# A change to a kernel

A Trainium2 kernel in Tile. Each change is traced through the code before it is run; then its result is given, and at the end why.

## The inputs

From the reference program:

~~~python
D_MODEL = 1024
BATCH = 1
SEQ = 1024
DEPTH = 1
ATT_HEADS = 8
ATT_HEAD_DIM = D_MODEL // ATT_HEADS // 2
ATT_V_DIM = 2 * ATT_HEAD_DIM
ATT_WIDTH = ATT_HEADS * ATT_V_DIM
Q_BLOCK = 128
SSM_WIDTH = D_MODEL // 2
SSM_GROUP = 16
SSM_GROUPS = SSM_WIDTH // SSM_GROUP
SSM_STATE = 64
DT_MIN = 1e-3
DT_MAX = 1e-1
N_BRANCHES = 2
SPLIT_SIZES = [ATT_WIDTH] * 4 + [SSM_WIDTH] * 2 + [D_MODEL] * N_BRANCHES
IN_WIDTH = sum(SPLIT_SIZES)
EPS = 1e-5
kernel_name = 'hybrid_diffattn_s5_gated_block'
_first_inputs = setup_inputs
_narrow_inputs = setup_inputs
~~~

The reference program's inputs, by name, type and shape:

~~~text
x: float32 [1, 1024, 1024]
norm_g: float32 [1, 1024]
w_in: float32 [1, 1024, 7168]
lambda_q1: float32 [1, 64]
lambda_k1: float32 [1, 64]
lambda_q2: float32 [1, 64]
lambda_k2: float32 [1, 64]
subln_g: float32 [1, 128]
w_o_att: float32 [1, 1024, 1024]
ssm_lambda_re: float32 [1, 32, 64]
ssm_lambda_im: float32 [1, 32, 64]
ssm_log_dt: float32 [1, 32]
ssm_b_re: float32 [1, 32, 64, 16]
ssm_b_im: float32 [1, 32, 64, 16]
ssm_c_re: float32 [1, 32, 16, 64]
ssm_c_im: float32 [1, 32, 16, 64]
ssm_d: float32 [1, 32, 16]
w_glu: float32 [1, 512, 512]
b_glu: float32 [1, 512]
w_o_ssm: float32 [1, 512, 1024]
w_out: float32 [1, 1024, 1024]
final_g: float32 [1024]
~~~

## The kernel

This version passes the check below. Parts that the changes do not touch are left out, as marked.

~~~python
import math
from contextlib import ExitStack
import concourse.bass as bass
import concourse.tile as tile
from concourse import mybir
from concourse._compat import with_exitstack
from concourse.masks import make_identity
F32 = mybir.dt.float32
F32R = mybir.dt.float32r
I32 = mybir.dt.int32
AF = mybir.ActivationFunctionType
ALU = mybir.AluOpType
PSUM = bass.MemoryType.PSUM
BIG = 3.0e38
EPS = 1e-5
@with_exitstack
def kernel_body(
    ctx: ExitStack,
    tc: tile.TileContext,
    x: bass.AP,
    norm_g: bass.AP,
    w_in: bass.AP,
# ... lines 23 to 43 left out
):
    nc = tc.nc
    dbg = dbg or {}
    stop = dbg.get("stop", 99)
    D = x.shape[2]
    S = x.shape[1]
    H = 8
    NT = S // 128
# ... lines 52 to 55 left out
    def dump(name, ap):
        if name in dbg:
            nc.sync.dma_start(out=dbg[name], in_=ap)
    const = ctx.enter_context(tc.tile_pool(name="const", bufs=1))
    wst = ctx.enter_context(tc.tile_pool(name="wst", bufs=2))
    psP = ctx.enter_context(tc.tile_pool(name="psP", bufs=2, space=PSUM))
    pctx = ExitStack()
    psS = pctx.enter_context(tc.tile_pool(name="psS", bufs=3, space=PSUM))
    psT = pctx.enter_context(tc.tile_pool(name="psT", bufs=2, space=PSUM))
    psO = pctx.enter_context(tc.tile_pool(name="psO", bufs=1, space=PSUM))
    atp = ctx.enter_context(tc.tile_pool(name="atp", bufs=1, side="right"))
    drm = ctx.enter_context(tc.tile_pool(name="drm", bufs=1, space=bass.MemoryType.DRAM))
    def a4(name, shape=(128, S), dt=F32):
        return atp.tile(list(shape), dt, tag="a4", name=name, bufs=8)
    hctx = ExitStack()
    htp = hctx.enter_context(tc.tile_pool(name="htp", bufs=1, side="right"))
    ident = const.tile([128, 128], F32, name="ident")
    make_identity(nc, ident)
    mhalf = const.tile([128, 4], F32, name="mhalf")
    nc.gpsimd.memset(mhalf, -0.5)
    def rsqrt(dst, m):
        nc.gpsimd.tensor_tensor(out=dst, in0=m, in1=mhalf[:, 0:dst.shape[-1]], op=ALU.pow)
    def exp_exact(base, dst, src, n):
        def tl(k, dt=F32):
            a = base[:, 32 * "xnrpai".index(k):32 * "xnrpai".index(k) + n]
            return a if dt == F32 else a.bitcast(dt)
        v = nc.vector
        xs = tl("x")
# ... lines 84 to 86 left out
        MAG = 12582912.0
# ... lines 88 to 120 left out
    gcol = const.tile([128, 1], F32, name="gcol")
    gp = const.tile([128, 1], F32, name="gp")
    neglam = const.tile([128, 1], F32, name="neglam")
    hTh = htp.tile([128, 8, S], F32R, name="hTh")
    hTl = htp.tile([128, 8, S], F32R, name="hTl")
    raw0 = {}
    warm = const.tile([128, 1], F32, name="warm")
# ... lines 128 to 132 left out
    def raw(k):
        rpools.append(rpools.pop(0))
        return rpools[-1].tile([128, 8, 128], F32, name="wr", bufs=1).rearrange("p k c -> p (k c)").rearrange("p (k c) -> p k c", k=k)
    def wpool():
        wcount[0] += 1
        return wpools[wcount[0] % len(wpools)]
    def load_w0(wap, c0, K=8):
        wr = raw(8)[:, :K]
        nc.sync.dma_start(out=wr, in_=wap[:, c0:c0 + 128].rearrange("(k p) c -> p k c", p=128))
        return wr
    def load_w(wap, c0, K=8, tiles=None, wr=None):
        wp = wpool()
        wh, wl = tiles or (wp.tile([128, 8, 128], F32R, name="wh"), wp.tile([128, 8, 128], F32R, name="wl"))
        wh, wl = wh[:, :K], wl[:, :K]
        if wr is None:
            wr = load_w0(wap, c0, K)
        nc.scalar.activation(out=wh, in_=wr, func=AF.Copy)
        nc.gpsimd.tensor_tensor(out=wl, in0=wr, in1=wh.bitcast(F32), op=ALU.subtract)
        return wh, wl
    v = nc.vector
    gp_ = nc.gpsimd
    class Fill:
        def __init__(self):
            self.units = []
            self.gen = None
        def add(self, load, halves, K=8, rhs=lambda: (hTh, hTl)):
            self.units.append([load, halves, K, rhs, 0, None])
        def load(self, j, s):
            if j < len(self.units):
                u = self.units[j]
                while u[4] <= s:
                    u[5] = u[0](u[4], u[5])
                    u[4] += 1
        def run(self):
            j = 0
            while True:
# ... lines 169 to 174 left out
                for n, (q, b, done) in enumerate(halves):
                    ps = psP.tile([128, 512], F32, tag="P", name="pp")
                    wh, wl = w[q] if isinstance(w, list) else w
                    sl = slice(b * 512, (b + 1) * 512)
                    for k in range(K):
# ... lines 180 to 187 left out
        def __call__(self, n=10 ** 9):
            if self.gen is None:
                self.gen = self.run()
            for _ in range(n):
                if not next(self.gen):
                    return
    F = Fill()
    def unit(c0, done, halves=(0, 1), load=None):
        def ld(s, wr):
            return load_w(w_in2, c0, wr=wr) if s else load_w0(w_in2, c0)
        F.add(load or ld, [(0, b, done) for b in halves])
    def hs_(b):
        return slice(b * 512, (b + 1) * 512)
    ga = []
    def ga_unit(m):
        t = []
        def done(b, ps):
            if b == 0:
                t.append(a4("ga"))
            nc.scalar.activation(out=t[0][:, hs_(b)], in_=ps, func=AF.Tanh, scale=0.5)
            if b == 1:
                ga.append(t[0])
        unit(5120 + m * 128, done)
    uTs = {}
    def u_unit(m, al):
        def done(b, ps):
            if b == 0:
                uTs[m] = al("uT")
            nc.scalar.activation(out=uTs[m][:, hs_(b)], in_=ps, func=AF.Copy)
        unit(4096 + m * 128, done)
    def tt(eng, o, a, b, op):
        eng.tensor_tensor(out=o, in0=a, in1=b, op=op)
    SG = const.tile([128, 1], F32, name="SG")
    v.memset(SG[0:64], 1.0)
    v.memset(SG[64:128], -1.0)
    PR = const.tile([128, 32, 9], F32, name="PR")
    PI = const.tile([128, 32, 9], F32, name="PI")
    r8 = const.tile([128, 32], F32, name="r8")
    cr = const.tile([128, 32], F32, name="cr")
    ci = const.tile([128, 32], F32, name="ci")
    FC = const.tile([128, 32, 16], F32, name="FC")
    FS = const.tile([128, 32, 16], F32, name="FS")
    GC = const.tile([128, 32, 8], F32, name="GC")
    GS = const.tile([128, 32, 8], F32, name="GS")
    def params():
        s1, s2 = a4("scr"), a4("scr")
        at = [256]
        def st(n=32):
            at[0] += n
            return s2[:, at[0] - n:at[0]]
        def blk(k):
            t = s1[:, 256 * k:256 * k + 256] if k < 4 else s2[:, 0:256]
            return t.rearrange("p (a b) -> p a b", b=32)
        A, AL, NN, HS, HC = (blk(k) for k in range(5))
# ... lines 242 to 265 left out
        pt = psT.tile([128, 4, 128], F32, tag="T", name="ptl")
# ... lines 267 to 280 left out
        MAG = 12582912.0
        C1, C2 = 6.28125, 0.0019340515136718750
        C3 = 2.0 * math.pi - C1 - C2
        IT = 1.0 / (2.0 * math.pi)
# ... lines 285 to 294 left out
        for k in range(8):
            f = 1.0 if k == 0 else float(2 ** (k + 2))
            v.tensor_scalar(out=A[:, k, :], in0=thi, scalar1=f, scalar2=None, op0=ALU.mult)
            yield
# ... lines 299 to 314 left out
        SN = NN
# ... lines 316 to 329 left out
        CO = HC
# ... lines 331 to 364 left out
        tt(v, PI[:, :, 1], mag, SN[:, 0, :], ALU.mult)
        yield
        for k in range(2, 9):
            tt(v, t1, PR[:, :, k - 1], PR[:, :, 1], ALU.mult)
            yield
            tt(v, t2, PI[:, :, k - 1], PI[:, :, 1], ALU.mult)
            yield
            tt(v, PR[:, :, k], t1, t2, ALU.subtract)
            yield
            tt(v, t1, PR[:, :, k - 1], PI[:, :, 1], ALU.mult)
            yield
            tt(v, t2, PI[:, :, k - 1], PR[:, :, 1], ALU.mult)
            yield
            tt(v, PI[:, :, k], t1, t2, ALU.add)
            yield
        tt(v, r8, mag, mag, ALU.mult)
        yield
        for _ in range(2):
            tt(v, r8, r8, r8, ALU.mult)
            yield
        v.tensor_scalar(out=nre, in0=PR[:, :, 1], scalar1=-1.0, scalar2=None, op0=ALU.add)
        yield
        tt(v, t1, lre, lre, ALU.mult)
        yield
        tt(v, t2, lim, lim, ALU.mult)
        yield
        tt(v, t1, t1, t2, ALU.add)
        yield
        v.reciprocal(out=rden, in_=t1)
        yield
        tt(v, t1, nre, lre, ALU.mult)
        yield
        tt(v, t2, PI[:, :, 1], lim, ALU.mult)
        yield
        tt(v, t1, t1, t2, ALU.add)
        yield
        tt(v, cr, t1, rden, ALU.mult)
        yield
        tt(v, t1, PI[:, :, 1], lre, ALU.mult)
        yield
        tt(v, t2, nre, lim, ALU.mult)
        yield
        tt(v, t1, t1, t2, ALU.subtract)
        yield
        tt(v, ci, t1, rden, ALU.mult)
        yield
        v.tensor_scalar(out=ci, in0=ci, scalar1=SG, scalar2=-1.0, op0=ALU.mult, op1=ALU.mult)
        yield
    aD = drm.tile([H, 128, S], F32, name="aD")
    with ExitStack() as hs:
        ctx.enter_context(tc.manual_schedule(engines={getattr(mybir.EngineType, n) for n in ['PE', 'DVE']}))
        mctx0 = tc.manual_schedule(engines={mybir.EngineType.Activation, mybir.EngineType.Pool})
        mctx0.__enter__()
        hp = hs.enter_context(tc.tile_pool(name="hp", bufs=1))
        tn = hs.enter_context(tc.tile_pool(name="tn", bufs=3))
        E = hp.tile([128, S], F32, name="E")
        QL0 = hp.tile([128, S], F32R, name="QL0")
        QL1 = a4("QL1", dt=F32R)
        Q0 = hp.tile([128, S], F32R, name="QH0")
        Q1 = hp.tile([128, S], F32R, name="QH1")
        sz = hp.tile([128, S], F32, name="sz")
        vT = hp.tile([128, S], F32, name="vT")
        lo, hi = slice(0, 64), slice(64, 128)
        def d4(name, shape=(128, S), dt=F32):
            return hp.tile(list(shape), dt, tag="d4", name=name, bufs=4)
        hd = [dict() for _ in range(H + 1)]
        def z_unit(h):
            d = hd[h]
            def done(b, ps):
                sl = hs_(b)
                nc.scalar.activation(out=sz[:, sl], in_=ps, func=AF.Tanh, scale=0.5)
                nc.vector.scalar_tensor_tensor(out=sz[:, sl], in0=sz[:, sl], scalar=1.0, in1=ps, op0=ALU.add, op1=ALU.mult)
            unit(3072 + h * 128, done)
        def v_unit(h, **kw):
            d = hd[h]
            def done(b, ps):
                nc.scalar.activation(out=vT[:, hs_(b)], in_=ps, func=AF.Copy)
            unit(2048 + h * 128, done, **kw)
        def v_tr(h, b):
            d = hd[h]
            if b == 0:
                d["vh"] = hp.tile([128, 8, 128], F32R, name="vh")
                d["vl"] = hp.tile([128, 8, 128], F32R, name="vl")
            if True:
                pt = psT.tile([128, 4, 128], F32, tag="T", name="ptv")
                for j in range(4):
                    nc.tensor.transpose(pt[:, j, :], vT[:, (4 * b + j) * 128:(4 * b + j + 1) * 128], ident)
                s4 = slice(4 * b, 4 * b + 4)
                nc.scalar.activation(out=d["vh"][:, s4, :], in_=pt, func=AF.Copy)
                nc.vector.tensor_tensor(out=d["vl"][:, s4, :], in0=pt, in1=d["vh"][:, s4, :].bitcast(F32), op=ALU.subtract)
        def k_unit(h, **kw):
            d = hd[h]
            def done(b, ps):
                if b == 0:
                    d["K0"] = hp.tile([128, S], F32R, name="K0", bufs=2)
                    d["K1"] = hp.tile([128, S], F32R, name="K1", bufs=2)
                sl, K0, K1 = hs_(b), d["K0"], d["K1"]
                nc.scalar.activation(out=K0[lo, sl], in_=ps[lo], func=AF.Copy)
                nc.scalar.activation(out=K1[hi, sl], in_=ps[hi], func=AF.Copy)
                nc.vector.tensor_tensor(out=K0[hi, sl], in0=ps[lo], in1=K0[lo, sl].bitcast(F32), op=ALU.subtract)
                nc.vector.tensor_tensor(out=K1[lo, sl], in0=ps[hi], in1=K1[hi, sl].bitcast(F32), op=ALU.subtract)
            unit(1024 + h * 128, done, **kw)
        def q_unit(h, **kw):
            d = hd[h]
            def done(b, ps):
                sl = hs_(b)
                nc.scalar.activation(out=Q0[lo, sl], in_=ps[lo], func=AF.Copy, scale=-0.125 * 2 ** (h + 1))
                nc.sync.dma_start(out=Q0[hi, sl].bitcast(F32), in_=Q0[lo, sl].bitcast(F32))
                nc.scalar.activation(out=Q1[hi, sl], in_=ps[hi], func=AF.Copy, scale=-0.125 * 2 ** (h + 1))
                nc.sync.dma_start(out=Q1[lo, sl].bitcast(F32), in_=Q1[hi, sl].bitcast(F32))
                nc.vector.scalar_tensor_tensor(out=QL0[lo, sl], in0=ps[lo], scalar=-0.125 * 2 ** (h + 1), in1=Q0[lo, sl].bitcast(F32), op0=ALU.mult, op1=ALU.subtract)
                nc.vector.scalar_tensor_tensor(out=QL1[hi, sl], in0=ps[hi], scalar=-0.125 * 2 ** (h + 1), in1=Q1[hi, sl].bitcast(F32), op0=ALU.mult, op1=ALU.subtract)
            unit(h * 128, done, **kw)
        def stage_a(h, i, c):
            d = hd[h]
            K = (i + 1) * 128
            qs = slice(i * 128, (i + 1) * 128)
            if i % 4 == 0 and c == 0:
                d["zz"] = d.get("zz", []) + [tn.tile([128, 4], F32, name="zz4")]
            QH, QL, KK = ((Q0, QL0, d["K0"]), (Q1, QL1, d["K1"]))[c]
            t = hp.tile([128, S], F32, name=f"t{c}", bufs=2 - c)
            mns = []
            for k0 in range(0, K, 512):
                k1 = min(K, k0 + 512)
                ps = psS.tile([128, 512], F32, tag="S", name="ps")[:, 0:k1 - k0]
                nc.tensor.matmul(ps, QH[:, qs], KK[:, k0:k1], start=True, stop=False)
                nc.tensor.matmul(ps, QL[:, qs], KK[:, k0:k1], start=False, stop=True)
                mn = tn.tile([128, 1], F32, name=f"mn{c}")
                nc.vector.tensor_tensor_reduce(out=t[:, k0:k1], in0=ps, in1=E[:, S - K + k0:S - K + k1], op0=ALU.add, op1=ALU.min,
                                               scale=0.5 ** (h + 1), scalar=mns[0] if mns else BIG, accum_out=mn)
                mns.append(mn)
            mn = mns[-1]
            z = d["zz"][i // 4][:, i % 4:i % 4 + 1] if c == 0 else tn.tile([128, 1], F32, name="z1")
            nc.scalar.activation(out=t[:, :K], in_=t[:, :K], func=AF.Exp, scale=-1.0, bias=mn, accum_out=z)
            if c == 0:
                d["a", i] = t, z
                return
            d["c", i] = zip(d.pop(("a", i)), (t, z))
        def stage_c(h, i):
            d = hd[h]
            K = (i + 1) * 128
            P, Z = d.pop(("c", i))
            rz = tn.tile([128, 1], F32, name="rz")
            nc.vector.reciprocal(out=rz, in_=Z[1])
            cf = tn.tile([128, 1], F32, name="cf")
            nc.vector.scalar_tensor_tensor(out=cf, in0=Z[0], scalar=neglam, in1=rz, op0=ALU.mult, op1=ALU.mult)
            nc.vector.scalar_tensor_tensor(out=P[0][:, :K], in0=P[1][:, :K], scalar=cf, in1=P[0][:, :K], op0=ALU.mult, op1=ALU.add)
            d["pd", i] = P[0]
        def stage_b(h, i):
            d = hd[h]
            pd = d.pop(("pd", i))
            if i % 2 == 0:
                al = d4 if i % 4 == 0 else a4
                d["dT"] = [tuple(al(n, (128, 4, 2, 128), F32R) for n in ("dTh", "dTl")) for b in range(1 + i // 4)]
            for b in range((i + 4) // 4):
                n = min(4, i + 1 - 4 * b)
                pt = psT.tile([128, 4, 128], F32, tag="T", name="ptd")
                for k in range(n):
                    kk = 4 * b + k
                    nc.tensor.transpose(pt[:, k, :], pd[:, kk * 128:(kk + 1) * 128], ident)
                dTh, dTl = (t[:, 0:n, i % 2, :] for t in d["dT"][b])
                nc.scalar.activation(out=dTh, in_=pt[:, :n, :], func=AF.Copy)
                nc.vector.tensor_tensor(out=dTl, in0=pt[:, :n, :], in1=dTh.bitcast(F32), op=ALU.subtract)
        def stage_v(h, i):
            d = hd[h]
            if i % 2 == 1:
                p = i // 2
                if p % 2 == 0:
                    d["po"] = psO.tile([128, 4, 128], F32, tag="O", name="po")
                po = d["po"]
                c0 = 2 * (p % 2)
                for kk in range(i + 1):
                    j0 = 0 if kk < i else 1
                    dTh, dTl = (t[:, kk % 4, j0:2, :] for t in d["dT"][kk // 4])
                    o = po[:, c0 + j0:c0 + 2, :]
                    nc.tensor.matmul(o, d["vh"][:, kk, :], dTh, start=(kk == 0), stop=False)
                    nc.tensor.matmul(o, d["vl"][:, kk, :], dTh, start=False, stop=False)
                    nc.tensor.matmul(o, d["vh"][:, kk, :], dTl, start=False, stop=(kk == i))
        def stage_o(h, g):
            d = hd[h]
            os_ = hp.tile([128, 4, 128], F32, name="os")
            nc.scalar.activation(out=os_, in_=d["po"], func=AF.Copy)
            d["os"] = os_
        def stage_o1(h, g):
            d = hd[h]
            os_ = d["os"]
            pt = psT.tile([128, 4, 128], F32, tag="T", name="pto")
            for j in range(4):
                nc.tensor.transpose(pt[:, j, :], os_[:, j, :], ident)
            on = hp.tile([128, 4, 128], F32, name="on")
            nc.scalar.activation(out=on, in_=pt, func=AF.Copy)
            ss4 = tn.tile([128, 4], F32, name="ss4")
            for j in range(4):
                nc.scalar.activation(out=os_[:, j, :], in_=pt[:, j, :], func=AF.Square, accum_out=ss4[:, j:j + 1])
            d["o1"] = ss4, on
        def stage_o2(h, g):
            d = hd[h]
            ss4, on = d["o1"]
            zz4 = d["zz"][g]
            m4 = tn.tile([128, 4], F32, name="m4")
            v.scalar_tensor_tensor(out=m4, in0=zz4, scalar=EPS, in1=zz4, op0=ALU.mult, op1=ALU.mult)
            v.scalar_tensor_tensor(out=m4, in0=ss4, scalar=1.0 / 128, in1=m4, op0=ALU.mult, op1=ALU.add)
            r4 = tn.tile([128, 4], F32, name="r4")
            rsqrt(r4, m4)
            for j in range(4):
                nc.gpsimd.tensor_scalar(out=on[:, j, :], in0=on[:, j, :], scalar1=r4[:, j:j + 1], scalar2=None, op0=ALU.mult)
            d["on"] = on
        def stage_o3(h, g):
            d = hd[h]
            on = d["on"]
            pt = psT.tile([128, 4, 128], F32, tag="T", name="ptn")
            for j in range(4):
                nc.tensor.transpose(pt[:, j, :], on[:, j, :], ident)
            sl = hs_(g)
            if g == 0:
                d["aT"] = a4("aT")
            nc.vector.scalar_tensor_tensor(out=d["aT"][:, sl], in0=pt.rearrange("p a b -> p (a b)"), scalar=gp, in1=sz[:, sl],
                                           op0=ALU.mult, op1=ALU.mult)
            nc.sync.dma_start(out=aD[h, :, sl], in_=d["aT"][:, sl])
        pre = [d4(n, (128, 8, 128), F32R) for n in ("dTh", "dTl")]
        w0 = {}
        def first(n, fn, c0, tiles=None):
            def load(s, wr):
                if n not in w0:
                    if not s:
                        return raw0[n]
                    w0[n] = load_w(w_in2, c0, tiles=tiles, wr=wr)
                return w0[n]
            return load
        l0 = [(k_unit, first("k", k_unit, 1024)), (q_unit, first("q", q_unit, 0)), (v_unit, first("v", v_unit, 2048, pre))]
        for b in range(2):
            for fn, load in l0:
                fn(0, halves=(b,), load=load)
        z_unit(0)
        for h in range(H):
            if h + 1 < H:
                k_unit(h + 1)
                v_unit(h + 1)
            else:
                ga_unit(0)
                ga_unit(1)
            if h > 0:
                z_unit(h)
            if h + 1 < H:
                q_unit(h + 1)
        u_unit(0, lambda n: vT)
        ga_unit(2)
        ga_unit(3)
        NX = dict(xn=0)
        g1 = a4("g1")[0:1]
        par = params()
        xt_al = [lambda: d4("xt")] * 4 + [lambda: hp.tile([128, S], F32, tag="K0", name="xt", bufs=2), lambda: hp.tile([128, S], F32, tag="K1", name="xt", bufs=2), lambda: hp.tile([128, S], F32, tag="vl", name="xt"), lambda: hp.tile([128, S], F32, tag="vh", name="xt")]
        nc.scalar.dma_start(out=g1, in_=norm_g)
        xts = []
        for s in range(NT):
            xt = xt_al[s]()
            nc.sync.dma_start(out=xt, in_=x2[s * 128:(s + 1) * 128, :])
            xts.append(xt)
            if s in (3, 5, 7):
                n, c0 = {3: ("k", 1024), 5: ("q", 0), 7: ("v", 2048)}[s]
                raw0[n] = a4("wr0", (128, 8, 128))
                nc.sync.dma_start(out=raw0[n], in_=w_in2[:, c0:c0 + 128].rearrange("(k p) c -> p k c", p=128))
        next(par)
        ones = tn.tile([1, 128], F32, name="ones", bufs=1)
        v.memset(ones, 1.0)
        G = hp.tile([128, S], F32, tag="t1", name="G")
        def L(n):
            for _ in range(n):
                if next(par, "lam") == "lam":
                    L.left = 0
                    return
        def X_a(s):
            ss = tn.tile([128, 1], F32, name="xss")
            nc.scalar.activation(out=vT, in_=xts[s], func=AF.Square, scale=1.0 / math.sqrt(D), accum_out=ss)
            if s in ():
                nc.gpsimd.tensor_tensor(out=xn, in0=xts[s], in1=G, op=ALU.mult)
            nc.gpsimd.tensor_scalar(out=ss, in0=ss, scalar1=EPS, scalar2=None, op0=ALU.add)
            rs = tn.tile([128, 1], F32, name="xrs")
            rsqrt(rs, ss)
            if s in ():
                nc.gpsimd.tensor_scalar(out=xn, in0=xn, scalar1=rs, scalar2=None, op0=ALU.mult)
            NX[s] = rs
        def X_b(s):
            rs = NX[s]
            xn = sz if s % 3 == 2 else hp.tile([128, S], F32, tag="t0", name="xn", bufs=2)
            NX[s] = xn,
            if s not in ():
                v.scalar_tensor_tensor(out=xn, in0=xts[s], scalar=rs, in1=G, op0=ALU.mult, op1=ALU.mult)
        def X_c(s, qs=(0, 1)):
            xn = NX[s][0]
            sl = slice(s * 128, (s + 1) * 128)
            for q in qs:
                kq = slice(4 * q, 4 * q + 4)
                pt = psS.tile([128, 4, 128], F32, tag="S", name="ptx")
                for k in range(4):
                    nc.tensor.transpose(pt[:, k, :], xn[:, (4 * q + k) * 128:(4 * q + k + 1) * 128], ident)
                nc.scalar.activation(out=hTh[:, kq, sl], in_=pt, func=AF.Copy)
                v.tensor_tensor(out=hTl[:, kq, sl], in0=pt, in1=hTh[:, kq, sl].bitcast(F32), op=ALU.subtract)
        X_a(0)
        X_a(1)
        X_a(2)
        nc.gpsimd.iota(E, pattern=[[-1, S]], base=S - 128, channel_multiplier=1, allow_small_or_imprecise_dtypes=True)
        nc.gpsimd.affine_select(out=E, in_=E, pattern=[[-1, S]], base=S - 128, channel_multiplier=1, compare_op=ALU.is_ge, fill=BIG)
        for b in range(2):
            pg = psS.tile([128, 512], F32, tag="S", name="pg")
            nc.tensor.matmul(pg, ones, g1[:, b * 512:b * 512 + 512], start=True, stop=True)
            v.tensor_copy(out=G[:, b * 512:b * 512 + 512], in_=pg)
        X_b(0)
        X_b(1)
        X_a(3)
        X_b(2)
        X_c(0)
        F.load(0, 1)
        X_c(1)
        X_b(3)
        X_c(2)
        X_a(4)
        X_c(3)
        F(4)
        X_b(4)
        X_a(5)
        F.load(1, 1)
        X_a(6)
        nc.gpsimd.memset(QL0[64:128].bitcast(F32), 0.0)
        F(8)
        X_b(5)
        L(5)
        X_c(4)
        F(8)
        X_a(7)
        X_b(6)
        L(4)
        X_c(5)
        F.load(2, 1)
        nc.gpsimd.memset(QL1[0:64].bitcast(F32), 0.0)
        F(12)
        X_c(6)
        X_b(7)
        L(7)
        F(12)
        X_c(7)
        F(28)
        L(99)
        mctx0.__exit__(None, None, None)
        CF = lambda t,i,p: (2 if p in (0,1) else 0) if t>=4 else 0
        def P_(t, p):
            i = t % 8
            cost = 0
            n = CF(t, i, p)
            while cost < n:
                cost += next(par, 99) or 1
        for t in range(8 * H + 4):
            h, i = divmod(t, 8)
            if t == 8 * H + 1:
                BSX = a4("BSX", (128, 2, 32, 16))
                for k, (a, b) in enumerate(((ssm_b_re, ssm_b_im), (ssm_b_im, ssm_b_re))):
                    nc.scalar.dma_start(out=BSX[0:64, k], in_=a[0].rearrange("g p h -> p g h"))
                    nc.scalar.dma_start(out=BSX[64:128, k], in_=b[0].rearrange("g p h -> p g h"))
                cre = ssm_c_re[0].rearrange("g h p -> (g h) p")
                cim = ssm_c_im[0].rearrange("g h p -> (g h) p")
                cn = a4("cn", (128, 2, 4, 2, 64))[:, 0]
                nc.scalar.dma_start(out=cn[:, :, 0, :], in_=cre.rearrange("(t r) p -> r t p", r=128))
                nc.scalar.dma_start(out=cn[:, :, 1, :], in_=cim.rearrange("(t r) p -> r t p", r=128))
            h1, i1 = divmod(t - 1, 8)
            if t < 8 * H:
                stage_a(h, i, 0)
            P_(t, 0)
            F(8 if h == 0 else 6)
            if t < 8 * H:
                stage_a(h, i, 1)
            P_(t, 1)
            F(8 if h == 0 else 6)
            if 1 <= t <= 8 * H:
                stage_b(h1, i1)
            if i == 6:
                stage_o2(h, 0)
            if i == 2 and h > 0:
                stage_o2(h - 1, 1)
            P_(t, 2)
            F(8 if h == 0 else 6)
            if t < 8 * H:
                stage_c(h, i)
            if (i == 1 and 0 < h < H) or t == 0:
                v_tr(h, 0)
            P_(t, 3)
            F(9 if h == 0 else 6)
            if (i == 1 and 0 < h < H) or t == 3:
                v_tr(h, 1)
            if 1 <= t <= 8 * H:
                stage_v(h1, i1)
                if i1 in (3, 7):
                    stage_o(h1, i1 // 4)
            if i == 1 and h > 0:
                stage_o1(h - 1, 1)
            if i == 5:
                stage_o1(h, 0)
            if i == 7:
                stage_o3(h, 0)
# ... lines 763 to 768 left out
    mp = mctx.enter_context(tc.tile_pool(name="mp", bufs=1))
    def m4(name, shape=(128, S), dt=F32):
        return mp.tile(list(shape), dt, tag="m4", name=name, bufs=4)
    def u4(name, shape=(128, S), dt=F32):
        return mp.tile(list(shape), dt, tag="u4", name=name, bufs=3)
    sctx = ExitStack()
    sp = sctx.enter_context(tc.tile_pool(name="sp", bufs=1))
    ps5 = sctx.enter_context(tc.tile_pool(name="ps5", bufs=1, space=PSUM))
    btags = {"ptc": "W", "ptW": "W", "pk": "K", "ptU": "U", "px": "X", "py": "Y", "pty": "Y", "ptu0": "W", "ptu1": "U"}
    def bank(name):
        return ps5.tile([128, 4, 128], F32, tag=btags[name], name=name, bufs=2 if btags[name] == "Y" else 1)
    def s4(tag, bufs, shape=(128, S), name=None):
        return sp.tile(list(shape), F32, tag=tag, name=name or tag, bufs=bufs)
    def m2(tag, bufs, shape=(128, 4, 128), name=None):
        return sp.tile(list(shape), F32, tag=tag, name=name or tag, bufs=bufs)
    def bc16(a):
        return a.unsqueeze(2).to_broadcast([128, 32, 16])
    def u_tr(b, q):
        uv = uTs[b].rearrange("p (c j) -> p j c", j=8)
        if q == 0:
            Us[b] = u4("U", (128, 8, 128))
        U = Us[b]
        if True:
            pt = bank("ptu%d" % q).rearrange("p a b -> p (a b)").rearrange("p (g j h) -> p g j h", g=8, j=4)
            for j in range(4):
                nc.tensor.transpose(pt[:, :, j, :], uv[:, 7 - (4 * q + j), :], ident)
            nc.scalar.activation(out=U[:, :, 64 * q:64 * q + 64], in_=pt.rearrange("p g j h -> p g (j h)"), func=AF.Copy)
    Us = {}
    sD = drm.tile([4, 128, S], F32, name="sD")
    def zs_unit(m):
        t = []
        def done(b, ps):
            if b == 0:
                t.append(m4("zs"))
            z = t[0][:, hs_(b)]
            nc.scalar.activation(out=z, in_=ps, func=AF.Tanh, scale=0.5)
            v.scalar_tensor_tensor(out=z, in0=z, scalar=1.0, in1=ps, op0=ALU.add, op1=ALU.mult)
            if b == 1:
                nc.sync.dma_start(out=sD[m], in_=t[0])
        unit(4608 + m * 128, done)
    for fn, m in [('u', 1), ('g', 4), ('z', 0), ('z', 1), ('u', 2), ('z', 2), ('z', 3), ('u', 3), ('g', 5), ('g', 6), ('g', 7)]:
        (zs_unit if fn == "z" else ga_unit if fn == "g" else lambda m: u_unit(m, u4))(m)
    BB = s4("BB", 1, (128, 2, 32, 16))
    bt = m2("XP", 2, (128, 32, 16), "bt")
# ... lines 813 to 816 left out
    CT = s4("CT", 1, (128, 2, 32, 16))
    cws = []
    for i, cb in enumerate((((0, 1.0), (1, -1.0)), ((1, -1.0), (0, -1.0)))):
        cw = m2("xsw", 2, (128, 4, 2, 64), "cw")
        for k, (which, sg) in enumerate(cb):
            v.tensor_scalar(out=cw[:, :, k, :], in0=cn[:, :, which, :], scalar1=sg, scalar2=None, op0=ALU.mult)
        cws.append(cw)
    for k in range(2):
        tt(v, BB[:, k], BSX[:, k], bc16(cr), ALU.mult)
        tt(v, bt, BSX[:, 1 - k], bc16(ci), ALU.mult)
        tt(v, BB[:, k], BB[:, k], bt, ALU.add if k == 0 else ALU.subtract)
    dT = const.tile([128, 32], F32, tag="cr", name="dT")[0:16]
    nc.scalar.dma_start(out=dT, in_=ssm_d[0].rearrange("g h -> h g"))
# ... lines 830 to 837 left out
    NTO = 2
    Toeps = [sp.tile([128, 4, 128], F32, name=f"Toep{i}") for i in range(NTO)]
# ... lines 840 to 844 left out
    def stage_pa(i):
# ... lines 846 to 848 left out
        def pw(a, o, n):
            return a[:, gs, o:o + n].unsqueeze(3).to_broadcast([128, 4, n, 16])
        def cb(a, n):
            return a[:, gs, :].unsqueeze(2).to_broadcast([128, 4, n, 16])
        W = m2("W", 2, (128, 4, 8, 16))
# ... lines 854 to 858 left out
    def stage_pw(i):
        d = sb[i]
        W = d["W"]
        pt = bank("ptW")
        for g in range(4):
            nc.tensor.transpose(pt[:, g, :], W[:, g].rearrange("p j h -> p (j h)"), ident)
        Win = m2("Win", 1)
        nc.scalar.activation(out=Win, in_=pt, func=AF.Copy)
        d.update(Win=Win)
    def stage_pb(i):
        d = sb[i]
        pw, cb, gs, g0 = d["pw"], d["cb"], d["gs"], d["g0"]
        CA = sp.tile([128, 4, 9, 16], F32, name="CA", bufs=2)
        tmp = m2("tc", 1, (128, 4, 8, 16))
        v.tensor_copy(out=CA[:, :, 0, :], in_=CT[:, 0, gs, :])
        tt(v, CA[:, :, 1:9], cb(CT[:, 0], 8), pw(PR, 1, 8), ALU.mult)
        tt(v, tmp, cb(CT[:, 1], 8), pw(PI, 1, 8), ALU.mult)
        tt(v, CA[:, :, 1:9], CA[:, :, 1:9], tmp, ALU.add)
        d.update(CA=CA)
    def stage_pk(i):
        d = sb[i]
        CA, gs, g0 = d["CA"], d["gs"], d["g0"]
        pk = bank("pk")
        for g in range(4):
            nc.tensor.matmul(pk[0:16, g, :], BB[:, 0, g0 + g, :], CA[:, g, 0:8, :].rearrange("p t h -> p (t h)"), start=True, stop=True)
        Kt = m2("W", 2, name="Kt")[0:16]
        nc.scalar.activation(out=Kt, in_=pk[0:16], func=AF.Copy)
        d.update(Kt=Kt)
    def stage_pt(i):
        d = sb[i]
        Kt, gs = d["Kt"], d["gs"]
        Dd = m2("tc", 1, (128, 4, 128), name="Dd")[0:16, :, 0:16]
        tt(v, Dd, dT[:, gs].unsqueeze(2).to_broadcast([16, 4, 16]), ident[0:16, 0:16].unsqueeze(1).to_broadcast([16, 4, 16]), ALU.mult)
        tt(v, Kt[:, :, 0:16], Kt[:, :, 0:16], Dd, ALU.add)
        Toep = Toeps[i % NTO]
        for j in range(8):
            nc.sync.dma_start(out=Toep[16 * (7 - j):16 * (8 - j), :, 16 * j:128], in_=Kt[:, :, 0:128 - 16 * j])
        d.update(Toep=Toep)
    def stage_pc(i):
        d = sb[i]
        gs = d["gs"]
        COS = m2("COS", 2, (128, 4, 8, 16))
        SIN = m2("SIN", 2, (128, 4, 8, 16))
        tcs = m2("tc", 1, (128, 4, 8, 16))
        tsn = m2("tw", 1, (128, 4, 8, 16), "tsn")
        def fine(a):
            return a[:, gs, :].unsqueeze(2).to_broadcast([128, 4, 8, 16])
        def coarse(a):
            return a[:, gs, :].unsqueeze(3).to_broadcast([128, 4, 8, 16])
# ... lines 908 to 913 left out
        COS, SIN = (t.rearrange("p g a b -> p g (a b)") for t in (COS, SIN))
        d.update(COS=COS, SIN=SIN)
    def stage_x1(i):
        d = sb[i]
        U = Us[i // 2]
        pt = bank("ptU")
        for g in range(4):
            nc.tensor.transpose(pt[:, g, :], U[:, 4 * (i % 2) + g, :], ident)
        UT = m2("UT", 2)
        nc.scalar.activation(out=UT, in_=pt, func=AF.Copy)
        d.update(UT=UT)
    def stage_x2(i):
        d = sb[i]
        UT, COS, SIN = d["UT"], d["COS"], d["SIN"]
# ... lines 928 to 935 left out
        XP = m2("XP", 2)
# ... lines 937 to 952 left out
    def stage_x4(i):
        d = sb[i]
        XP, xw_ = d["V"], d["xw"]
        tt(v, XP[:, :, 1:128], XP[:, :, 1:128], xw_[:, :, 0:127], ALU.subtract)
# ... lines 957 to 963 left out
        py = bank("py").rearrange("p a b -> p (a b)").rearrange("p (l g h) -> p l g h", l=8, g=4)
# ... lines 965 to 971 left out
    def stage_yb(i):
        yq, pyf = sb[i]["yq"], sb[i]["pyf"]
        v.scalar_tensor_tensor(out=yq, in0=yq, scalar=1.0, in1=pyf, op0=ALU.add, op1=ALU.mult)
        nc.scalar.activation(out=yq, in_=yq, func=AF.Tanh, scale=math.sqrt(2.0 / math.pi))
    def stage_yc(i):
        yq, pyf = sb[i]["yq"], sb[i]["pyf"]
        v.scalar_tensor_tensor(out=yq, in0=yq, scalar=1.0, in1=pyf, op0=ALU.add, op1=ALU.mult)
    def stage_y2(i):
        b, q = divmod(i, 2)
        if q == 1:
            y1 = y1s[b]
            y = m4("yT")
            for r in range(2):
                pt = bank("pty")
                for l in range(4):
                    nc.tensor.transpose(pt[:, l, :], y1[:, 4 * r + l, :], ident)
                nc.scalar.activation(out=y.rearrange("p (c l) -> p l c", l=8)[:, 4 * r:4 * r + 4, :], in_=pt, func=AF.Copy, scale=0.5)
            yT[b] = y
    tm = [None] * 8
    def gs_unit(m, al):
        def done(b, ps):
            if b == 0:
                tm[m] = al("tm")
            nc.scalar.activation(out=tm[m][:, hs_(b)], in_=ps, func=AF.Tanh, scale=0.5)
        unit(6144 + m * 128, done)
# ... lines 997 to 1005 left out
    NS = 10
# ... lines 1007 to 1019 left out
        F(NS)
        if i > 0:
            stage_y(i - 1)
        stage_x3(i)
        if i % 2 == 1 and i < 7:
            u_tr(i // 2 + 1, 0)
        F(NS)
        if i < 7:
            stage_pw(i + 1)
        if i > 0:
            stage_yb(i - 1)
        if i < 7:
            stage_pc(i + 1)
        F(NS)
        if i < 7:
            stage_pk(i + 1)
        if i > 0:
            stage_yc(i - 1)
        if i % 2 == 1 and i < 7:
            u_tr(i // 2 + 1, 1)
        F(NS)
        if i < 7:
            stage_pt(i + 1)
    gs_unit(0, u4)
    stage_y2(6)
    F(9)
    stage_x4(7)
    F(9)
    stage_y(7)
    F(6)
    stage_yb(7)
    F(6)
    stage_yc(7)
    F(6)
    stage_y2(7)
    sctx.close()
    ps1 = ctx.enter_context(tc.tile_pool(name="ps1", bufs=6, space=PSUM))
    def bank(name):
        return ps1.tile([128, 4, 128], F32, tag="B", name=name)
    xp = mctx.enter_context(tc.tile_pool(name="xp", bufs=1))
    def x4(name, shape=(128, S), dt=F32):
        return xp.tile(list(shape), dt, tag="x4", name=name, bufs=NX)
    NX = 11
    def hl(pairs):
        class R:
            def __getitem__(self, idx):
                return pairs[idx[1]][:, idx[2]]
        return R()
    def split(src, nm, scale, al):
        th = al[0](nm + "h", dt=F32R)
        tl = al[1](nm + "l", dt=F32R)
        nc.scalar.activation(out=th, in_=src, func=AF.Copy, scale=scale)
        if scale == 1.0:
            v.tensor_tensor(out=tl, in0=src, in1=th.bitcast(F32), op=ALU.subtract)
        else:
            v.scalar_tensor_tensor(out=tl, in0=src, scalar=scale, in1=th.bitcast(F32), op0=ALU.mult, op1=ALU.subtract)
        return th, tl
    def w4_unit(wap, c0, halves, rhs):
        def ld(s, wr):
            if not s:
                wr = raw(4)
                nc.sync.dma_start(out=wr, in_=wap[:, c0:c0 + 256].rearrange("(k p) c -> p k c", p=128))
                return wr
            t = [wst.tile([128, 8, 128], F32R, name=n).rearrange("p k c -> p (k c)").rearrange("p (k c) -> p k c", k=4) for n in ("wh", "wl")]
            nc.scalar.activation(out=t[0], in_=wr, func=AF.Copy)
            gp_.tensor_tensor(out=t[1], in0=wr, in1=t[0].bitcast(F32), op=ALU.subtract)
            return [tuple(a[:, :, q * 128:(q + 1) * 128] for a in t) for q in range(2)]
        F.add(ld, halves, K=4, rhs=rhs)
    wst2 = mctx.enter_context(tc.tile_pool(name="wst2", bufs=1))
    rpools.append(wst2)
    bgl = const.tile([128, 4], F32, name="bgl")
    nc.scalar.dma_start(out=bgl, in_=b_glu[0].rearrange("(m p) -> p m", p=128))
    v.tensor_scalar(out=bgl, in0=bgl, scalar1=0.5, scalar2=None, op0=ALU.mult)
    sm = []
    for m in range(4):
        t = (u4 if m < 2 else x4)("sm")
        nc.scalar.dma_start(out=t, in_=sD[m])
        sm.append(t)
    ysp = [split(y, "ys", 1.0, (x4, x4)) for i, y in enumerate(yT)]
    yH, yL = hl([a for a, _ in ysp]), hl([b for _, b in ysp])
    def glu_done(m):
        def done(b, ps):
            sl = hs_(b)
            gt, y = xp.tile([128, 512], F32, name="gt", bufs=2), yT[m][:, sl]
            nc.scalar.activation(out=gt, in_=ps, func=AF.Tanh, scale=0.5, bias=bgl[:, m:m + 1])
            v.scalar_tensor_tensor(out=y, in0=gt, scalar=1.0, in1=y, op0=ALU.add, op1=ALU.mult)
            tt(v, sm[m][:, sl], sm[m][:, sl], y, ALU.mult)
        return done
    TM = [u4, x4, m4, m4, m4, m4, u4, u4]
    gs_unit(1, x4)
    for m in (0, 2):
        w4_unit(w_glu[0], m * 128, [(q, b, glu_done(m + q) if b == 0 else None) for q in range(2) for b in range(2)], lambda: (yH, yL))
        h = F.units[-1][1]
        for q in range(2):
            h[2 * q + 1] = (q, 1, h[2 * q][2])
    for m in range(2, 8):
        gs_unit(m, TM[m])
    F(48 + 96 + 48)
    ssp = [split(a, "ss", 0.25, (x4, x4)) for i, a in enumerate(sm)]
    sH, sL = hl([a for a, _ in ssp]), hl([b for _, b in ssp])
    def ws_done(m, b, ps):
        t = tm[m][:, hs_(b)]
        v.scalar_tensor_tensor(out=t, in0=t, scalar=1.0, in1=ps, op0=ALU.add, op1=ALU.mult)
    for m in range(0, 8, 2):
        w4_unit(w_o_ssm[0], m * 128, [(q, b, lambda b, ps, k=m + q: ws_done(k, b, ps)) for q in range(2) for b in range(2)], lambda: (sH, sL))
    aHs, aLs = [], []
    aH, aL = hl(aHs), hl(aLs)
    msp = []
    MA = [x4] * 5 + [m4] * 2 + [u4]
    def ya_unit(m):
        def ld(s, wr):
            return load_w(w_o_att[0], m * 128, wr=wr) if s else load_w0(w_o_att[0], m * 128)
        mm = []
        def done(b, ps):
            if b == 0:
                mm.extend((MA[m]("mgh", dt=F32R), MA[m]("mgl", dt=F32R)))
            sl = hs_(b)
            g = ga[m][:, sl]
            v.scalar_tensor_tensor(out=g, in0=g, scalar=1.0, in1=ps, op0=ALU.add, op1=ALU.mult)
            tt(v, g, g, tm[m][:, sl], ALU.add)
            nc.scalar.activation(out=mm[0][:, sl], in_=g, func=AF.Copy, scale=0.5)
            v.scalar_tensor_tensor(out=mm[1][:, sl], in0=g, scalar=0.5, in1=mm[0][:, sl].bitcast(F32), op0=ALU.mult, op1=ALU.subtract)
            if b == 1:
                msp.append(tuple(mm))
        F.add(ld, [(0, b, done) for b in range(2)], rhs=lambda: (aH, aL))
    F(6 * 48)
    hctx.close()
    actx = ExitStack()
    ap = actx.enter_context(tc.tile_pool(name="ap", bufs=1, side="right"))
    for m in range(8):
        ya_unit(m)
    for h in range(8):
        t = x4("aT")
        nc.scalar.dma_start(out=t, in_=aD[h])
        aHs.append(ap.tile([128, S], F32R, name="aH", bufs=8))
        aLs.append(ap.tile([128, S], F32R, name="aL", bufs=8))
        for b in range(2):
            sl = hs_(b)
            nc.scalar.activation(out=aHs[h][:, sl], in_=t[:, sl], func=AF.Copy)
            v.tensor_tensor(out=aLs[h][:, sl], in0=t[:, sl], in1=aHs[h][:, sl].bitcast(F32), op=ALU.subtract)
        F(24)
    w_out2 = w_out[0]
    def load_wo(q, n, al):
        th, tl = (f(nm, (128, 2, 512), F32R) for f, nm in zip(al, ("woh", "wol")))
        wr = raw(2)
        nc.sync.dma_start(out=wr, in_=w_out2[256 * q:256 * q + 256, n * 512:(n + 1) * 512].rearrange("(k p) c -> p k c", p=128))
        nc.scalar.activation(out=th, in_=wr, func=AF.Copy)
        gp_.tensor_tensor(out=tl, in0=wr, in1=th.bitcast(F32), op=ALU.subtract)
        return th, tl
    wo0, wo1 = [], []
    for m in range(8):
        F(48)
        if m % 2 == 1:
            wo0.append(load_wo(m // 2, 0, (a4, a4)))
    actx.close()
    fp = ctx.enter_context(tc.tile_pool(name="fp", bufs=1, side="right"))
    Gf = u4("Gf")
    nc.scalar.dma_start(out=Gf, in_=final_g.partition_broadcast(128))
    xr = []
    for s in range(NT):
        t = fp.tile([128, D], F32, name="xr", bufs=NT)
        nc.scalar.dma_start(out=t, in_=x2[s * 128:(s + 1) * 128, :])
        xr.append(t)
    def f4(name, shape, dt):
        return fp.tile(list(shape), dt, tag="f4", name=name, bufs=8)
    for q in range(4):
        wo1.append(load_wo(q, 1, (f4, f4)))
    fss = []
    fsq = x4("fsq")
    for n, wo in enumerate((wo0, wo1)):
        for s in range(NT):
            ps = bank("pf").rearrange("p a b -> p (a b)")
            ssl = slice(s * 128, (s + 1) * 128)
            for k in range(8):
                wh, wl = (t[:, k % 2, :] for t in wo[k // 2])
                nc.tensor.matmul(ps, msp[k][0][:, ssl], wh, start=(k == 0), stop=False)
                nc.tensor.matmul(ps, msp[k][0][:, ssl], wl, start=False, stop=False)
                nc.tensor.matmul(ps, msp[k][1][:, ssl], wh, start=False, stop=(k == 7))
            xs = xr[s][:, n * 512:(n + 1) * 512]
            tt(v, xs, ps, xs, ALU.add)
            gf = Gf[:, n * 512:(n + 1) * 512]
            if n == 0:
                ss = fp.tile([128, 1], F32, name="fss", bufs=NT)
                nc.scalar.activation(out=fsq[:, 0:512], in_=xs, func=AF.Square, scale=1.0 / math.sqrt(D), accum_out=ss)
                gp_.tensor_scalar(out=ss, in0=ss, scalar1=EPS, scalar2=None, op0=ALU.add)
                tt(gp_, xs, xs, gf, ALU.mult)
                fss.append(ss)
            else:
                ms = fp.tile([128, 1], F32, name="fms", bufs=2)
                o1 = fsq[:, (s % 2) * 512:(s % 2) * 512 + 512]
                v.tensor_tensor_reduce(out=o1, in0=xs, in1=xs, op0=ALU.mult, op1=ALU.add, scale=1.0 / D, scalar=fss[s], accum_out=ms)
                rs = fp.tile([128, 1], F32, name="frs", bufs=2)
                rsqrt(rs, ms)
                x0 = xr[s][:, 0:512]
                nc.scalar.activation(out=x0, in_=x0, func=AF.Copy, scale=rs)
                v.scalar_tensor_tensor(out=xs, in0=xs, scalar=rs, in1=gf, op0=ALU.mult, op1=ALU.mult)
                for e, c in ((nc.scalar, slice(0, 512)), (nc.sync, slice(512, D))):
                    e.dma_start(out=out2[ssl, c], in_=xr[s][:, c])
    mctx.close()
_INS = ["x", "norm_g", "w_in", "lambda_q1", "lambda_k1", "lambda_q2", "lambda_k2", "subln_g", "w_o_att",
        "ssm_lambda_re", "ssm_lambda_im", "ssm_log_dt", "ssm_b_re", "ssm_b_im", "ssm_c_re", "ssm_c_im",
        "ssm_d", "w_glu", "b_glu", "w_o_ssm", "w_out", "final_g"]
_OUTS = [((1, 1024, 1024), "float32")]
def kernel(**inputs):
    import numpy as _np
    import concourse.bacc as _bacc
    import concourse.tile as _tile
    from concourse import mybir as _mybir
    from concourse.bass_utils import run_bass_kernel_spmd as _run
    nc = _bacc.Bacc("TRN2", target_bir_lowering=False, num_devices=1)
    arrays, args = {}, []
    for name in _INS:
        a = _np.ascontiguousarray(inputs[name])
        arrays[f"in_{name}_dram"] = a
        args.append(nc.dram_tensor(f"in_{name}_dram", a.shape, _mybir.dt.from_np(a.dtype), kind="ExternalInput").ap())
    for i, (shape, dtype) in enumerate(_OUTS):
        dt = _mybir.dt.from_np(_np.dtype(dtype))
        args.append(nc.dram_tensor(f"out_{i}_dram", shape, dt, kind="ExternalOutput").ap())
    with _tile.TileContext(nc) as tc:
        kernel_body(tc, *args)
    r = _run(nc, [arrays], core_ids=[0])
    return r.results[0]["out_0_dram"]
_INS = ["x", "norm_g", "w_in", "lambda_q1", "lambda_k1", "lambda_q2", "lambda_k2", "subln_g", "w_o_att",
        "ssm_lambda_re", "ssm_lambda_im", "ssm_log_dt", "ssm_b_re", "ssm_b_im", "ssm_c_re", "ssm_c_im",
        "ssm_d", "w_glu", "b_glu", "w_o_ssm", "w_out", "final_g"]
_OUTS = [((1, 1024, 1024), "float32")]
~~~

## The check

Each version is built for the chip and then run in the instruction-level simulator with its race detector on. The run must end, and the outputs must be finite and agree with the reference within bounds. A version can fail by a data race, a semaphore race, a deadlock, NaN or inf, wrong values, a read of memory that it has not written, or a refusal by the build. The simulator fills memory that was never written with NaN and refuses most reads of bytes that still belong to an earlier tile. Tile gives a tile its slot at its first write; tiles of one tag take their slots in the order in which the code first writes them, while other ready work may be reordered; a deadlock over slots is found when the kernel is built.

## Change 1, to the kernel above

~~~diff
--- before.py
+++ after.py
@@ -514,7 +514,7 @@
             d = hd[h]
             pd = d.pop(("pd", i))
             if i % 2 == 0:
-                al = d4 if i % 4 == 0 else a4
+                al = d4 if i % 4 == 0 or (h, i) == (H - 1, 6) else a4
                 d["dT"] = [tuple(al(n, (128, 4, 2, 128), F32R) for n in ("dTh", "dTl")) for b in range(1 + i // 4)]
             for b in range((i + 4) // 4):
                 n = min(4, i + 1 - 4 * b)
@@ -607,7 +607,7 @@
                 z_unit(h)
             if h + 1 < H:
                 q_unit(h + 1)
-        u_unit(0, lambda n: vT)
+        u_unit(0, a4)
         ga_unit(2)
         ga_unit(3)
         NX = dict(xn=0)
@@ -1169,8 +1169,8 @@
     wo0, wo1 = [], []
     for m in range(8):
         F(48)
-        if m % 2 == 1:
-            wo0.append(load_wo(m // 2, 0, (a4, a4)))
+        if m in (1, 3, 5, 6):
+            wo0.append(load_wo(m // 2, 0, (a4, a4) if m < 6 else (x4, x4)))
     actx.close()
     fp = ctx.enter_context(tc.tile_pool(name="fp", bufs=1, side="right"))
     Gf = u4("Gf")
~~~

### Trace

1. The diff, hunk by hunk.
 - `stage_b`: for (h, i) = (7, 6) the four dT tiles come from tag "d4" (pool hp, bufs=4) instead of "a4" (bufs=8).
 - `u_unit(0, a4)`: uT of block 0 gets its own a4 tile instead of reusing `vT`.
 - `load_wo`: called at m = 1, 3, 5, 6 instead of 1, 3, 5, 7. The fourth call takes `(x4, x4)`, which is tag "x4" with `bufs=NX`, NX = 11. All tiles are 4 KiB per partition.

2. Hunk 1. Is d4 free when stage_b(7,6) writes it at t=63? `d["dT"]` for i=4 has `range(1 + i // 4)` = 2 pairs, so 4 d4 tiles. Their last readers are the matmuls of stage_v(7,5) at t=62, which precede t=63 on PE. The new tiles are written by stage_b(7,6) and stage_b(7,7), and read by stage_v(7,7) at t=64. No later d4 allocation is printed. The four slots turn over without a cycle.

3. Hunk 2, timing. A unit with K=8 costs 2 × 24 = 48 steps.
 - Queue before head 7: 192 + 144 + 6·192 = 1488.
 - Budget before t=56: 72 + 8·33 + 6·192 = 1488, which matches.
 - At 24 steps per trip: ga0 at t=56-57, ga1 at 58-59, z7 at 60-61, u0 at 62-63, ga2 at 64-65, ga3 at 66-67.

4. Hunk 2, slots in a4.
 - At t=63: QL1, ga0, ga1, uT, aT(7) = 5 without `scr`, since the four dT tiles left the tag.
 - After t=63 QL1 is dead; its last reader is stage_a(7,7,1).
 - At t=66: ga0, ga1, uT, aT(7), ga2, BSX, cn, ga3 = 8 without `scr`, with bufs=8.
 
 Could params' `scr` tiles still be held? Part of `params` is left out, so the exact end cannot be counted. A late s2 would make ga3's ScalarE write wait for a slot. PE could still fill the second "P" buffer meanwhile, so no cycle shows in the printed lines.

5. Hunk 2, readers. `uTs[m] = al("uT")` binds the name at half 0, and both halves are written by `nc.scalar.activation(out=uTs[m][:, hs_(b)]...)`. u_tr(0, ·) reads `uTs[b]`; its call is in a left-out part, but `Us[0]` must exist before stage_x1(0). By ga4 the tag holds at most ga0-3, uT, BSX, cn and ga4 = 8. By ga5-7 the three temporaries have had their readers. No unwritten byte is read.

6. Hunk 3, index. m//2 for 1, 3, 5, 6 gives q = 0, 1, 2, 3, so wo0 keeps its order and `wo[k // 2]` reads the right rows. The raw load, the ScalarE copy and the GpSimd subtract all stay in SBUF with unchanged dtypes. `f(nm, (128, 2, 512), F32R)` fits x4's signature. The values would be right.

7. Hunk 3, earlier x4 traffic, by order of first write.
 - sm for m=2,3: 2 tiles; ys pairs: 8; tm[1]: 1. That is 11.
 - ss pairs: 8 in place of ys, with sm 2 and tm[1] = 11.
 - aT ×8 are transient, read by the splits to aH/aL.
 
 The constant 11 agrees with these peaks.

8. Hunk 3, the live set at m=6. `MA = [x4] * 5 + [m4] * 2 + [u4]`, and each ya unit takes `MA[m]("mgh"...)` and `MA[m]("mgl"...)`. Units 0 to 4 therefore hold 5 × 2 = 10 x4 tiles. tm[1] dies with unit 1's second half. At `F(48)` per m, units 0..6 have been issued before the m=6 load, so all ten come before it in the tag's order. One slot of 11 is free. The unchanged code gives that slot to `fsq = x4("fsq")`.

9. Is any of the ten released before wo0[3] needs it? Their readers are `nc.tensor.matmul(ps, msp[k][0][:, ssl], wh, ...)` and its `msp[k][1]` companion, for every k, every s and both n. None is free before n=1, s=7.
 - woh of q=3 takes slot 11.
 - wol of q=3 is the twelfth live tile and must wait for an mg tile.
 - The first output tile (n=0, s=0) reads wl from `wo[3]` at k=6, where `wo[k // 2]` is wo0[3].
 
 PE is under `manual_schedule`, so that matmul precedes all later ones. wol waits for the last matmuls on an mg tile, and those stand behind a matmul that reads wol. The cycle is closed.

10. Could the reduced a4 demand help? a4 holds ga6, ga7 and six wo tiles after m=5, which is 8 and legal, but it is another tag in another pool. It lends nothing to x4.

11. Forecast. Hunks 1 and 2 look sound. Hunk 3 asks for 10 mg + 2 wo = 12 simultaneous tiles, before fsq, in an 11-slot tag. This does not depend on timing and should be reported as a slot deadlock while the kernel is built, before any value is computed.

Verdict before the run: it deadlocks (chance of passing: 3 in 100).

### Result

The version deadlocked.

~~~text
DeadlockException: Deadlock detected!
Tile wr_9422 (needed by I-9423, InstDMACopy from kernel.py::1165) is waiting for a slot of tag 'wr' (without tag= or offset=, a tile's tag is its name) of pool 'wst' (bufs=1); all of that tag's slots are held by wr_9372.
Tile wol_9371 (needed by I-9375, InstTensorTensor from kernel.py::1167) is waiting for a slot of tag 'x4' of pool 'xp' (bufs=11); all of that tag's slots are held by mgh_8873, mgh_8939, mgh_9005, mgh_9077, mgh_9143, mgl_8874, mgl_8940, mgl_9006, mgl_9078, mgl_9144, woh_9370.
If the tiles on a line above must be live at the same time, raise bufs= for their tag or give some of them another tag.
  line 1238, in kernel: with _tile.TileContext(nc) as tc:
~~~

## Trying a fix

Step 9 found this fault. In the message, wol_9371 waits on tag 'x4' (bufs=11), held by five mgh, five mgl and woh_9370; wr_9422 waits behind wr_9372 in 'wst'. The pair can take two slots outside x4; a4 has eight for eight wo tiles.

~~~diff
--- before.py
+++ after.py
@@ -1171,5 +1171,5 @@
         F(48)
         if m in (1, 3, 5, 6):
-            wo0.append(load_wo(m // 2, 0, (a4, a4) if m < 6 else (x4, x4)))
+            wo0.append(load_wo(m // 2, 0, (a4, a4)))
     actx.close()
     fp = ctx.enter_context(tc.tile_pool(name="fp", bufs=1, side="right"))
~~~

The load stays at m=6. Its woh takes the a4 slot of ga6 and its wol that of ga7, whose readers belong to unit 7 and need no wo tile. x4 then holds ten mg tiles plus fsq, 11 of 11. The risk is the raw wr tile held until unit 7 ends, should unit 7's own load need that buffer; its prefetch and the pool rotation make this unlikely. Hunks 1 and 2 might still hide a later fault. Chance of passing: 90 in 100.

The patched version passed the check.

The run confirms that the patch cures the fault for the check; it was not run on a chip. The move to m=6 stays. Given up is the x4 placement, so `wol` waits until unit 7 is done with ga7. The words on prefetch and rotation guess at left-out lines. No hunk was tested alone.

## Why change 1 failed

The deciding rule is the first-write slot rule together with the printed PE order: a tile that finds its tag full waits for a last reader, and under `manual_schedule` that reader cannot pass a matmul that needs the waiting tile. Before the change all eight wo tiles lay in a4, whose ga tiles are read by the ya units and by no output matmul, and `fsq` had the eleventh x4 slot.

On a chip. The build stops while the instructions are being ordered, so no program exists and nothing reaches a chip.

The trace in hindsight. The forecast was right. Steps 8 and 9 decided it, and both hold: the count of live x4 tiles, and the matmul order that closes the cycle.

Steps 4 and 5 leaned on left-out lines, for the life of `scr` and for the call of `u_tr`. The pass of the patched version, which keeps hunks 1 and 2, settles both doubts for that check.

In the patched version both wo tiles of q=3 are in a4, and `fsq` has the eleventh x4 slot again.

To carry over. When a load is moved to another tag, count the tiles live in that tag at the load and those first written after it, and check whether the last readers of the live ones stand behind work that needs the new tile, be it by a manually set engine order, as on PE here, or by their data.
